# A change to a kernel

A Trainium2 kernel in raw Bass. Each change is traced through the code before it is run; then its result is given, and at the end why.

## The inputs

From the reference program:

~~~python
D_MODEL = 1024
BATCH = 1
SEQ = 256
DEPTH = 2
N_MIXERS = 2
POOL_WINDOWS = (2, 4, 8, 16)
N_POOL_GROUPS = len(POOL_WINDOWS)
POOL_GROUP_DIM = D_MODEL // N_POOL_GROUPS
HEAD_DIM = 64
N_HEADS = D_MODEL // HEAD_DIM
DIL_CONFIGS = ((128, 1), (512, 4), (2048, 16))
N_DIL_GROUPS = len(DIL_CONFIGS)
ATTN_WIDTH = N_HEADS * HEAD_DIM
QKV_WIDTH = N_DIL_GROUPS * 3 * ATTN_WIDTH
D_FF = 2816
MACARON_WEIGHT = 0.5
ALPHA = (2.0 * DEPTH) ** 0.25
BETA = (8.0 * DEPTH) ** -0.25
LN_EPS = 1e-5
MASK_VALUE = -1e30
CTX_LEN = 256
GRID_W = 64
EPS = 1e-6
N_MOD = 9
FNET_GROUPS = 4
FNET_GROUP_DIM = 128
FNET_DIM = FNET_GROUPS * FNET_GROUP_DIM
NA_HEADS = 8
NA_HEAD_DIM = 64
NA_DIM = NA_HEADS * NA_HEAD_DIM
NA_KH = 8
NA_KW = 16
AB_IN_DIM = FNET_DIM + 3 * NA_DIM
AB_OUT_DIM = FNET_DIM + NA_DIM
MLA_HEADS = 8
MLA_NOPE = 128
MLA_ROPE = 64
MLA_V = 128
MLA_Q_RANK = 384
MLA_KV_RANK = 128
MLA_IN_DIM = MLA_Q_RANK + MLA_KV_RANK + MLA_ROPE
ROPE_BASE = 10000.0
Q_BLOCK = 128
def setup_inputs(seed=0):
    out = dict(first_inputs(seed))
    for name, value in second_inputs(seed + 1).items():
        if name != "x":
            out[name + "_2"] = value
    return out
def setup_inputs(seed=0):
    import zlib
    import numpy as np
    out = dict(_drawn_inputs(seed))
    spreads = {}
    factors = {'norm_g_2': 8.0,
     'ab_rpb_2': 8.0,
     'mla_g_q_2': 8.0,
     'mla_g_kv_2': 24.094,
     'final_g_2': 7.884}
    for name, (base, spread) in spreads.items():
        noise = np.random.default_rng([zlib.crc32(name.encode()), seed]).standard_normal(out[name].shape)
        drawn = base * np.exp(spread * noise) if base else spread * noise
        out[name] = jnp.asarray(drawn.astype(out[name].dtype))
    for name, factor in factors.items():
        out[name] = (out[name] * factor).astype(out[name].dtype)
    return out
~~~

## The kernel

This version passes the check below. Parts that the changes do not touch are left out, as marked.

~~~python
from contextlib import ExitStack
import numpy as np
import concourse.bass as bass
from concourse import mybir
F32 = mybir.dt.float32
F32R = mybir.dt.float32r
ALU = mybir.AluOpType
ACT = mybir.ActivationFunctionType
AX_X = mybir.AxisListType.X
P = 128
S = 256
D = 1024
DC = D // P
F = 2816
FC = F // P
DEPTH = 2
# ... lines 17 to 22 left out
NA_HEADS = 8
# ... lines 24 to 27 left out
N_MOD = 9
MODC = N_MOD * DC
GRID_W = 64
GRID_H = S // GRID_W
RPB_H, RPB_W = 15, 31
UNIT = 2048
RAW_SLOTS = 4
SPLIT_SLOTS = 3
H_CHUNKS = 24
FAR = 1e32
class Engine:
    def __init__(self, sem):
        self.sem, self.count, self.queue, self.seen = sem, 0, [], {}
    def wait(self, *marks):
        for mark in marks:
            if isinstance(mark, list):
                self.wait(*mark)
            elif mark is not None and self.seen.get(mark[0].name, 0) < mark[1]:
                self.seen[mark[0].name] = mark[1]
                self.queue.append(lambda e, m=mark: e.wait_ge(m[0], m[1]))
    def run(self, op, *marks):
        self.wait(*marks)
        self.count += 1
        self.queue.append(lambda e: op(e).then_inc(self.sem, 1))
        return (self.sem, self.count)
    def quiet(self, op, *marks):
        self.wait(*marks)
        self.queue.append(op)
    def dma(self, out, in_, slot, *marks):
        self.wait(*marks)
        slot[1] += 16
        self.queue.append(lambda e: e.dma_start(out, in_).then_inc(slot[0], 16))
        return (slot[0], slot[1])
# ... lines 61 to 63 left out
def build_program(nc, a, out):
    with ExitStack() as ctx:
        place = [nc.sbuf_base + (-nc.sbuf_base) % 64]
        def at(name, shape, dtype, offset):
            return nc.alloc_sbuf_tensor_at(name, shape, dtype, offset=offset)
        def room(nbytes):
            here = place[0]
            place[0] += nbytes + (-nbytes) % 64
            assert place[0] <= nc.sbuf_usable_end, (place, nc.sbuf_usable_end)
            return here
        def sb(name, shape, dtype=F32):
            return at(name, shape, dtype, room(4 * int(np.prod(shape[1:]))))
        m = {}
        m["x"] = sb("x", [P, DC, 2 * S])
        m["in_hi"] = sb("in_hi", [P, DC, 2 * S], F32R)
        m["in_lo"] = sb("in_lo", [P, DC, 2 * S], F32R)
        base = room(4 * 2 * H_CHUNKS * S)
        m["h_hi"] = at("h_hi", [P, H_CHUNKS * S], F32R, base)
        m["h_lo"] = at("h_lo", [P, H_CHUNKS * S], F32R, base + 4 * H_CHUNKS * S)
        m["work"] = at("work", [P, 2 * H_CHUNKS * S], F32, base)
        m["raw"] = [sb(f"raw{i}", [P, UNIT]) for i in range(RAW_SLOTS)]
        m["hi"] = [sb(f"hi{i}", [P, UNIT], F32R) for i in range(SPLIT_SLOTS)]
        m["lo"] = [sb(f"lo{i}", [P, UNIT], F32R) for i in range(SPLIT_SLOTS)]
        base = room(4 * DC * 2 * S)
        m["tmp"] = at("tmp", [P, DC * 2 * S], F32, base)
        m["latent"] = at("latent", [P, 2560], F32R, base + 4 * 1536)
        m["const"] = sb("const", [P, 2048])
        m["ident"] = sb("ident", [P, P])
        m["mean_w"] = sb("mean_w", [P, P])
        m["stat"] = sb("stat", [P, 4, 2 * S])
# ... lines 94 to 104 stand in the diff
        for i in range(RAW_SLOTS):
            sems[f"raw{i}"] = ctx.enter_context(nc.semaphore(f"raw{i}_landed"))
        for n in ("consts", "rows", "tokens", "context", "table", "rpb", "bias", "out"):
            sems[n] = ctx.enter_context(nc.semaphore(f"{n}_landed"))
        plan = []
        Program(nc, a, out, m, sems, plan, True).emit()
        program = Program(nc, a, out, m, sems, plan, False)
# ... lines 112 to 116 left out
        block.vector(program.dve.play)
        block.tensor(program.pe.play)
class Program:
    def __init__(self, nc, a, out, m, sems, plan, dry):
        self.nc, self.a, self.out, self.m, self.plan, self.dry = nc, a, out, m, plan, dry
# ... lines 122 to 131 stand in the diff
        self.norm_added, self.norm_sum = {}, {}
        self.norming = None
        self.in_read = None
        self.h_read = None
# ... lines 136 to 179 stand in the diff
        assert self.bank_free[b] != "held"
        self.pe.wait(self.bank_free[b])
        self.bank_free[b] = "held"
        return b, self.m["banks"][b]
    def mm(self, out, lhs, rhs, start=True, stop=True, mark=False):
        op = lambda e: e.matmul(out, lhs, rhs, start=start, stop=stop)
        return self.pe.run(op) if mark else self.pe.quiet(op)
    def mm3(self, out, w, x, start, stop, mark=False):
        self.mm(out, w[0], x[0], start=start, stop=False)
        self.mm(out, w[0], x[1], start=False, stop=False)
        return self.mm(out, w[1], x[0], start=False, stop=stop, mark=mark)
    def transpose(self, out, in_, mark=False):
        n = in_.shape[0]
        op = lambda e: e.transpose(out, in_, self.m["ident"][0:n, 0:n])
        return self.pe.run(op) if mark else self.pe.quiet(op)
    def project(self, w_dram, n_out, x, N, evacuate, backwards=False):
        K = w_dram.shape[0] // P
        view = w_dram.rearrange("(k p) n -> p k n", p=P)
        width = min(2 * P, n_out)
        for c0 in sorted(range(0, n_out, width), reverse=backwards):
            if self.norming and N == 2 * S:
                unit, hi, lo = self.weights(view[:, :, c0:c0 + width], ahead=SPLIT_SLOTS - 1)
                taken = self.start_product(unit, hi, lo)
            else:
                unit, hi, lo = self.weights(view[:, :, c0:c0 + width])
                taken = self.product(unit, hi, lo, width, K, x, N, self.advance if self.norming else None)
            for i, (b, ps, mark) in enumerate(taken):
                evacuate(c0 // P + i, b, ps, mark)
        return mark
    def project_gated(self, w_dram, layer, slot):
        x, x0, x1 = (self.stage_in(t0, n) for t0, n in ((0, 2 * S), (0, S), (S, S)))
        view = w_dram.rearrange("(k p) n -> p k n", p=P)
        residual = self.add_gated(layer, slot, (0, 1))
        def add(d, b, ps, mark):
            self.bank_free[b] = residual(d, ps, mark)
        self.project(w_dram[:, 0:D - 2 * P], D - 2 * P, x, 2 * S, add)
        unit, hi, lo = self.weights(view[:, :, D - 2 * P:])
        for s in (0, 1):
            residual = self.add_gated(layer, slot, (s,))
            taken = self.open_banks(2 * P)
            marks = self.accumulate(hi, lo, taken, DC, (x0, x1)[s], 0, S,
                                    self.start_norm if s else None)
            self.in_read = marks[1]
            for j in (0, 1):
                self.bank_free[taken[j][2]] = residual(DC - 2 + j, taken[j][3], marks[j])
        self.used[unit] = marks[1]
        self.advance()
    def open_banks(self, width):
        return [(j, min(P, width - j)) + self.bank() for j in range(0, width, P)]
    def accumulate(self, hi, lo, taken, K, x, t0, n, midway=None):
        marks = []
        for k in range(K):
# ... lines 232 to 234 left out
            for j, w, b, ps in taken:
                mark = self.mm3(ps[0:w, t0:t0 + n], (hi[:, k, j:j + w], lo[:, k, j:j + w]), x_k,
                                k == 0, k == K - 1, mark=k == K - 1)
                if k == K - 1:
                    marks.append(mark)
        return marks
    def product(self, unit, hi, lo, width, K, x, N, midway=None):
        taken = self.open_banks(width)
        marks = self.accumulate(hi, lo, taken, K, x, 0, N, midway)
        self.used[unit] = marks[-1]
        return [(t[2], t[3], mark) for t, mark in zip(taken, marks)]
    def start_product(self, unit, hi, lo):
        taken = self.open_banks(2 * P)
        self.accumulate(hi, lo, taken, DC, self.stage_in(0, S), 0, S, self.advance)
        marks = self.accumulate(hi, lo, taken, DC, self.stage_in(S, S), S, S)
        self.used[unit] = marks[-1]
        return [(t[2], t[3], mark) for t, mark in zip(taken, marks)]
# ... lines 252 to 257 left out
    def stage_in(self, lo_t, n):
        hi, lo = self.m["in_hi"], self.m["in_lo"]
        streams = range(lo_t // S, (lo_t + n) // S)
        def chunk(k):
            ready = self.in_ready[k]
            self.pe.wait([ready[s] for s in streams] if isinstance(ready, dict) else ready)
            return hi[:, k, lo_t:lo_t + n], lo[:, k, lo_t:lo_t + n]
        return chunk
    def setup(self):
        m, a, act, dve, pe, sync, pool = self.m, self.a, self.act, self.dve, self.pe, self.sync, self.pool
        tok = m["tmp"][:, :].rearrange("p (s t d) -> p s t d", s=2, t=2)
# ... lines 269 to 274 stand in the diff
            [(0, "norm_g_2", 48), (48, "pool_scale", 8), (56, "final_g_2", 8), (64, "mla_g_q_2", 3),
             (67, "mla_g_kv_2", 1), (68, "c_2", 8), (76, "c_ctx_2", 8)],
            [(0, "ada_b_2.0", 72)],
            [(0, "ada_b_2.1", 72)],
        ]
        n_rows, landed = [], None
        for g, parts in enumerate(plan):
            for r0, name, n in parts:
                src = a[name]
                landed = act.dma(rows[r0:r0 + n, g * P:(g + 1) * P], src, self.slot["rows"])
            n_rows.append(r0 + n)
        self.context_landed = act.dma(tok[:, 1, :, :], a["ctx_2"].rearrange("b (t p) d -> p (b t) d", p=P),
                                      self.slot["context"])
        self.const_tables = act.dma(m["const"][:, :], a["k_block1"], self.slot["table"])
        pe.wait(consts)
        self.transpose_in(tok[:, 0], x_in, 0)
        pe.wait(landed)
        self.col = {}
        b, ps = self.bank()
        for g, n in enumerate(n_rows):
            mark = self.transpose(ps[:, g * P:g * P + n], rows[0:n, g * P:(g + 1) * P], mark=g == 3)
            for r0, name, k in plan[g]:
                self.col[name] = g * P + r0
        read = act.run(lambda e: e.activation(m["cols"][:, 0:96], ps[:, 0:96], ACT.Copy), mark)
        read = act.run(lambda e: e.activation(m["cols"][:, 128:212], ps[:, 128:212], ACT.Copy))
        for g in (2, 3):
            read = act.run(lambda e, g=g: e.activation(
                m["cols"][:, g * P:g * P + 72], ps[:, g * P:g * P + 72], ACT.Copy))
        self.bank_free[b] = read
# ... lines 304 to 321 stand in the diff
        for d in range(DC):
            b, ps = self.bank()
            for t in range(2):
                mark = self.transpose(ps[:, t * P:(t + 1) * P], tok[:, t, d * P:(d + 1) * P], mark=t == 1)
            x = m["x"][:, d, t0:t0 + S]
            done = self.dve.run(lambda e, x=x, ps=ps: e.tensor_copy(x, ps[:, 0:S]), mark)
            self.bank_free[b] = self.x_ready[stream * DC + d] = done
            if stream == 0:
                self.in_ready.append(self.split_act(d, t0, x, done))
        self.tmp_read = self.tmp_read + [mark]
    def split_act(self, d, t0, x, mark, n=S):
# ... lines 333 to 385 stand in the diff
        gate, up = (w.rearrange("(k p) n -> p k n", p=P) for w in (w_gate, w_up))
        down = w_down.rearrange("(f p) n -> p f n", p=P)
        h_hi, h_lo = (m[k][:, :].rearrange("p (f t) -> p f t", t=N) for k in ("h_hi", "h_lo"))
        room = H_CHUNKS * S // N
# ... lines 390 to 392 left out
        for first, last in groups:
            h_ready = {}
            for f0 in range(first, last, 2):
                products = start(gate[:, :, 0:2 * P], up[:, :, 0:2 * P]) if start and f0 == 0 else []
                for w in (gate, up)[len(products):]:
                    if self.norming:
                        unit, hi, lo = self.weights(w[:, :, 0:2 * P], ahead=SPLIT_SLOTS - 1)
                        products.append(self.start_product(unit, hi, lo))
# ... lines 401 to 408 stand in the diff
                    (bg, g, g_mark), (bu, u, u_mark) = products[0][f - f0], products[1][f - f0]
                    s = gates[:, f % 2, 0:N]
                    h32 = gates[:, 2 + f % 2, 0:N]
                    dh, dl = h_hi[:, f - first, :], h_lo[:, f - first, :]
                    slot_read = split_h[-2:-1] if len(split_h) > 1 else self.stat_read
                    silu = act.run(lambda e, s=s, g=g: e.activation(s, g[:, 0:N], ACT.Silu), g_mark,
                                   slot_read)
                    self.bank_free[bg] = silu
                    prod = dve.run(lambda e, s=s, u=u, o=h32: e.scalar_tensor_tensor(
                        o, s, 0.5, u[:, 0:N], ALU.mult, ALU.mult), silu, u_mark, slot_read)
                    self.bank_free[bu] = prod
                    hi_w = act.run(lambda e, o=dh, i=h32: e.activation(o, i, ACT.Copy), prod, self.h_read)
                    lo_w = dve.run(lambda e, o=dl, i=h32, h=dh: e.tensor_tensor(
# ... lines 422 to 429 stand in the diff
            if last == FC:
                act.quiet(lambda e: e.preload_act_table_set("natural_log_exp_and_others"))
            if before_down:
                before_down()
            parts = [(f, min(f + 8, last)) for f in range(first, last, 8)]
            by_stream = DC - 2 if N == 2 * S and last == FC else DC
            for d0 in range(0, by_stream, 2):
                taken = [self.bank(), self.bank()]
                for f0, f1 in parts:
                    unit, hi, lo = self.weights(down[:, f0:f1, d0 * P:d0 * P + 2 * P])
                    for d in range(2):
                        for f in range(f0, f1):
                            pe.wait(*h_ready[f])
                            mark = self.mm3(taken[d][1][:, 0:N],
                                            (hi[:, f - f0, d * P:d * P + P], lo[:, f - f0, d * P:d * P + P]),
                                            (h_hi[:, f - first, :], h_lo[:, f - first, :]),
                                            f == first, f == last - 1, mark=f == f1 - 1)
                        if f1 == last:
# ... lines 448 to 453 stand in the diff
                         for i, (f0, f1) in enumerate(parts)]
                for s in (0, 1):
                    taken = [self.bank(), self.bank()]
                    for (f0, f1), (unit, hi, lo) in zip(parts, units):
                        for d in range(2):
                            for f in range(f0, f1):
                                mark = self.mm3(
                                    taken[d][1][:, 0:S],
                                    (hi[:, f - f0, d * P:d * P + P], lo[:, f - f0, d * P:d * P + P]),
                                    [h[:, f - first, s * S:s * S + S] for h in (h_hi, h_lo)],
                                    f == first, f == last - 1, mark=f == f1 - 1)
                            if f1 == last:
                                b, ps = taken[d]
                                self.bank_free[b] = residual(by_stream + d, ps, mark, True, (s,))
                        if s == 1:
                            self.used[unit] = mark
                            if f0 == parts[0][0]:
# ... lines 471 to 473 left out
    def add_scaled(self, t0):
        def residual(d, ps, mark, last=True):
            x = self.m["x"][:, d, t0:t0 + S]
            done = self.dve.run(lambda e: e.scalar_tensor_tensor(
                x, x, ALPHA, ps[:, 0:S], ALU.mult, ALU.add), mark, self.x_ready[d])
            self.x_ready[d] = done
            self.feed_norm(d)
            return done
        return residual
    def add_gated(self, layer, slot, streams):
        def residual(d, ps, mark, last=True, part=streams):
            for s in part:
                x = self.m["x"][:, d, s * S:s * S + S]
                gate = self.m["mod"][:, layer, slot * DC + d, s:s + 1]
                p = ps[:, (s - part[0]) * S:(s - part[0] + 1) * S]
                done = self.dve.run(lambda e, x=x, g=gate, p=p: e.scalar_tensor_tensor(
                    x, p, g, x, ALU.mult, ALU.add), mark, self.x_ready[s * DC + d], self.mod_ready[layer])
                self.x_ready[s * DC + d] = done
            if last:
                self.feed_norm(d, part)
            return done
        return residual
    def norm_of(self, kind, streams=(0,), norming=None):
        self.norm = (kind, streams, norming)
    def feed_norm(self, d, streams=(0,)):
        m, act, dve = self.m, self.act, self.dve
        kind, all_streams, _ = self.norm
        t0, N = streams[0] * S, S * len(streams)
# ... lines 502 to 504 left out
        added_before = [self.norm_added.get(s) for s in streams]
        if kind == "rms":
            total = tmp[:, 0, t0:t0 + N]
            free = [self.tmp_read, self.norm_chunk_read.get(d)]
            added = act.run(lambda e: e.activation(tmp[:, d, t0:t0 + N], x[:, d, :], ACT.Square), ready, free)
            if d:
                added = dve.run(lambda e: e.tensor_tensor(total, total, tmp[:, d, t0:t0 + N], ALU.add), added,
                                added_before)
        elif d:
            total = tmp[:, 0, S:2 * S]
            first = x[:, 0, :] if d == 1 else total
            added = dve.run(lambda e: e.tensor_tensor(total, first, x[:, d, :], ALU.add), ready,
# ... lines 517 to 523 left out
    def mean_of(self, stream, total):
        b, ps = self.bank()
        self.pe.wait(self.norm_added[stream], self.mean_ready)
        mark = self.mm(ps[:, 0:S], self.m["mean_w"][:, :], total, mark=True)
        self.norm_sum[stream] = (b, ps, mark)
        self.norm_chunk_read = {}
    def inv_root(self, b, ps, N, mark, factor, eps, silu_next=False, t0=0, meanwhile=None):
# ... lines 531 to 534 left out
        self.bank_free[b] = var
# ... lines 536 to 544 left out
    def layer_norm(self, index, permuted=False, split=True, meanwhile=None):
# ... lines 546 to 549 left out
        b, ps, mark = self.norm_sum[0]
        b2, ps2 = self.bank()
        step = 2
        for r0 in range(0, DC, step):
            r = slice(r0, r0 + step)
            mean = ps[:, 0:S][:, None, :].broadcast_to([P, step, S])
# ... lines 556 to 558 left out
            pe.wait(sq)
# ... lines 560 to 562 left out
        self.bank_free[b] = sub
# ... lines 564 to 569 left out
        for d in range(DC):
            gain = m["cols"][:, self.col["ln_gain"] + index * DC + d:][:, 0:1]
            bias = m["cols"][:, self.col["ln_bias"] + index * DC + d:][:, 0:1]
# ... lines 573 to 635 left out
    def rms_both(self, layer, i, shift, scale):
# ... lines 637 to 641 left out
        b, ps, mark0 = self.norm_sum[0]
# ... lines 643 to 649 left out
        b, ps, mark1 = self.norm_sum[1]
# ... lines 651 to 653 left out
        done = self.rms_chunks(layer, shift, 1, range(DC), ready, root1, mark1)
        self.stat_read = self.tmp_read = [done]
    def rms_mod(self, layer, i, shift, scale, s=0, silu_next=True):
        gained = self.rms_gain(layer, i, scale)
        b, ps, mark = self.norm_sum[s]
# ... lines 659 to 661 left out
        done = self.rms_chunks(layer, shift, s, range(DC), self.in_ready, root, mark, gained)
        self.stat_read = self.tmp_read = [done]
    def pool_mixer(self):
# ... lines 665 to 668 left out
        mean = m["work"][:, 0:0 + 2 * S]
# ... lines 670 to 681 left out
        for g in reversed(range(4)):
            stat = m["stat"][:, g % 2, :].rearrange("p (d t) -> p d t", d=2)
            src, half = padded[:, 2 * g:2 * g + 2, :], 1
            n = W
            step = zero
            for i in range(g + 1):
                n -= half
                dst = sums[:, i % 2, :, 0:n]
                step = dve.run(lambda e, d=dst, s=src, n=n, h=half: e.tensor_tensor(
                    d, s[:, :, 0:n], s[:, :, h:h + n], ALU.add), step, u_ready[2 * g + 1])
                src, half = sums[:, i % 2], half * 2
# ... lines 693 to 695 left out
            step = dve.run(lambda e, s=src, f=first, inv=inv, o=stat: e.tensor_tensor(
                o, s[:, :, f:f + S], inv, ALU.mult), step, self.const_tables, prev[g % 2])
            step = dve.run(lambda e, u=u, o=stat: e.tensor_tensor(o, o, u, ALU.subtract), step)
# ... lines 699 to 705 left out
        view = a["pool_w_group"][0].rearrange("g (c p) e -> p (g c) e", p=P)
        unit, whi, wlo = self.weights(view)
        y_ready = {}
        for e_ in reversed(range(DC)):
            g, j = e_ // 2, (e_ % 2) * P
            pe.wait(mixed_ready[g])
# ... lines 712 to 725 left out
        self.used[unit] = mark
        self.stat_read = [y_ready[0]]
        residual = self.add_scaled(0)
        def add(d, b, ps, mark):
            self.bank_free[b] = residual(d, ps, mark)
        def y(k):
            pe.wait(y_ready[k])
            return h_hi[:, DC + k, :], h_lo[:, DC + k, :]
        self.h_read = self.project(a["pool_w_out"][0], D, y, S, add)
    def attend(self, items):
# ... lines 736 to 739 left out
        for step in range(n_items + 2):
# ... lines 741 to 761 left out
            if 1 <= step <= n_items:
# ... lines 763 to 767 left out
                pe.wait(s["exp"])
# ... lines 769 to 775 left out
            if step >= 2:
# ... lines 777 to 781 left out
                pe.wait(s["back"], it.get("ready"))
# ... lines 783 to 791 left out
    def turn_rows(self, rows, n_tiles, chunk0, n_chunks, ready):
        m, act, dve, pe = self.m, self.act, self.dve, self.pe
        N = n_tiles * P
        pe.wait(ready)
        marks = []
# ... lines 797 to 813 left out
        view = w_dram.rearrange("(k p) n -> p k n", p=P)
        width = min(UNIT // K, 512, n)
        done = []
# ... lines 817 to 833 left out
    def dilated_mixer(self):
# ... lines 835 to 844 left out
        for hq in range(HEADS // 4):
# ... lines 846 to 865 left out
            pe.wait(*ready)
# ... lines 867 to 892 left out
        residual = self.add_scaled(0)
# ... lines 894 to 908 left out
        src = self.a["ab_rpb_2"][0].rearrange("h r c -> (h r) c")
# ... lines 910 to 916 left out
    def na_bias_loads(self):
        bias = self.m["work"][:, 8192:8192 + 4096].rearrange("p (h t n) -> p h t n", h=NA_HEADS, t=2)
        self.na_bias, scratch, free = bias, self.a["scratch"], self.h_read
        self.sync.wait(self.rpb_stored)
        for h in range(NA_HEADS):
            for qr in range(GRID_H):
                row = h * RPB_H + RPB_H // 2 - qr
                src = bass.AP(scratch.tensor, row * GRID_W * P + GRID_W - 1,
                              [[P - 1, GRID_W], [GRID_W * P, GRID_H], [1, GRID_W]])
                p0 = (qr % 2) * GRID_W
                dst = bias[p0:p0 + GRID_W, h, qr // 2, :].rearrange("p (r c) -> p r c", r=GRID_H)
# ... lines 928 to 930 left out
    def mask_na_bias(self):
        m, bias = self.m, self.na_bias
# ... lines 933 to 936 left out
    def fourier_na_mixer(self, layer):
        m, act, dve, pe, a = self.m, self.act, self.dve, self.pe, self.a
        w_in = a["ab_w_in_2"][0]
        N = 2 * S
# ... lines 941 to 945 left out
        def keeper(name, dst, factor=1.0):
# ... lines 947 to 955 left out
        pe.wait(ready["u"], self.const_tables)
# ... lines 957 to 964 left out
        for c0, name, dst, factor in ((512, "q", qT, HEAD ** -0.5), (1024, "k", kT, 1.0)):
# ... lines 966 to 970 left out
        pe.wait(spec_ready)
# ... lines 972 to 986 left out
        pe.wait(ready["q"], ready["k"], v_done)
        items = []
        for t in range(4):
            for h in range(NA_HEADS):
# ... lines 991 to 995 left out
                def bias(o, ps, marks, h=h, t=t):
# ... lines 997 to 1003 left out
        done, summed = self.attend(items)
# ... lines 1005 to 1008 left out
    def mla_mixer(self, layer):
        m, act, dve, pe, a = self.m, self.act, self.dve, self.pe, self.a
        N = 2 * S
# ... lines 1012 to 1045 left out
        pe.wait(ready["kr"], tables)
# ... lines 1047 to 1051 left out
        self.bank_free[b2] = r0
        r1 = dve.run(lambda e: e.tensor_copy(kr[:, S:N], both[:, S:N]), m1, m2)
        r2 = dve.run(lambda e: e.tensor_tensor(kr[:, 0:S], both[:, 0:S], cos, ALU.mult))
        self.bank_free[b1] = r2
        kr_done = dve.run(lambda e: e.tensor_tensor(kr[:, 0:S], kr[:, 0:S], spare[:, 0:S], ALU.add), r0, r2)
        sq = m["tmp"][:, 1536:2560]
        def latent_norm(chunks, n, width, gain, his, los, marks):
            b, ps = self.bank()
            for d, c in enumerate(chunks):
                q = work[:, 7680 + d * n:7680 + (d + 1) * n]
                s = act.run(lambda e, q=q, c=c: e.activation(q, c, ACT.Square), marks[d], h_free)
                pe.wait(s)
# ... lines 1064 to 1075 left out
        kv_ready, mark = latent_norm([ckv], N, P, self.col["mla_g_kv_2"], [ckv_hi], [ckv_lo], [ready["kv"]])
        h_free = [h_free, mark]
        q_ready, mark = latent_norm([cq[:, c, :] for c in range(3)], S, Q_RANK, self.col["mla_g_q_2"],
                                    [cq_hi[:, c, :] for c in range(3)], [cq_lo[:, c, :] for c in range(3)],
                                    [ready[c] for c in range(3)])
        self.h_read = [h_free, mark]
        w_uq = a["mla_w_uq_2"][0].rearrange("(k p) n -> p k n", p=P)
        pe.wait(q_ready)
        for j in range(MLA_HEADS // 2):
            cols = w_uq[:, :, j * 384:(j + 1) * 384]
            heads = [cols[:, k, :].rearrange("p (h c) -> p h c", h=2) for k in range(3)]
            unit, hi, lo = self.weights(cols, [(k * 384 + first, heads[k][:, :, c0:c1]) for k in range(3)
                                               for first, c0, c1 in ((0, 0, NOPE), (2 * NOPE, NOPE, 192))])
            for part in range(3):
# ... lines 1090 to 1098 left out
                else:
                    raw = spare[:, 0:S]
                    c1 = act.run(lambda e, ps=ps: e.activation(raw, ps[:, 0:S], ACT.Copy), mark, kr_done)
                    self.bank_free[b] = c1
                    pe.wait(c1)
# ... lines 1104 to 1108 left out
                    d2 = dve.run(lambda e, o=o: e.tensor_tensor(o, raw, cos, ALU.mult), c1)
                    kr_done = dve.run(lambda e, o=o, t=t: e.tensor_tensor(o, o, t, ALU.add), d1, d2)
            self.used[unit] = mark
        unit, hi, lo = self.weights(a["mla_w_uk_2"][0].rearrange("(k p) n -> p k n", p=P))
        pe.wait(kv_ready)
        for h in range(MLA_HEADS):
            b, ps = self.bank()
            w = [t[:, 0, h * P:(h + 1) * P] for t in (hi, lo)]
            mark = self.mm3(ps[:, 0:N], w, (ckv_hi, ckv_lo), True, True, mark=True)
            kn_done = act.run(lambda e, ps=ps, h=h: e.activation(kn[:, h, :], ps[:, 0:N], ACT.Copy), mark)
            self.bank_free[b] = kn_done
        self.used[unit] = mark
        v_done, mark = self.value_rows(a["mla_w_uv_2"][0], lambda k: (ckv_hi, ckv_lo), 4,
                                       lambda t: v[:, t, :])
        self.tmp_read = [mark, kv_ready, q_ready]
        rows = m["tmp"][:, 0:2048].rearrange("p (t n) -> p t n", t=2)
        pe.wait(q_done, kn_done, v_done, kr_done)
        items = []
        for t in range(2):
            for h in range(MLA_HEADS):
                r = (h % 2) * ROPE
                def scores(ps, h=h, r=r, t=t):
                    self.mm(ps[:, 0:N], qn[:, h, t * P:(t + 1) * P], kn[:, h, :], True, False)
                    return self.mm(ps[:, 0:N], qr[r:r + ROPE, h // 2, t * P:(t + 1) * P],
                                   kr[r:r + ROPE, :], False, True, mark=True)
                items.append(dict(
                    n=N, scores=scores, bias=None, scale=float((NOPE + ROPE) ** -0.5), width=P,
                    values=[v[:, k, h * P:(h + 1) * P] for k in range(4)],
                    o=rows[:, t, h * P:(h + 1) * P]))
        done, summed = self.attend(items)
        self.h_read = summed
        turned = self.turn_rows(lambda t: rows[:, t, :], 2, 0, DC, done)
        residual = self.add_gated(layer, 5, (0,))
        def add(d, b, ps, mark):
            self.bank_free[b] = residual(d, ps, mark)
        self.in_ready = turned
        self.in_read = self.project(a["mla_w_o_2"][0], D, self.stage_in(0, S), S, add)
    def finish(self):
        m, dve, act, pe = self.m, self.dve, self.act, self.pe
        b, ps, mark = self.norm_sum[0]
# ... lines 1149 to 1152 left out
        for d in range(DC):
            x, g = m["x"][:, d, 0:S], m["cols"][:, g0 + d:g0 + d + 1]
            n = dve.run(lambda e, x=x, g=g: e.scalar_tensor_tensor(x, x, g, y, ALU.mult, ALU.mult), root)
            pe.wait(n)
            b, ps = self.bank()
# ... lines 1158 to 1160 left out
            done = act.run(lambda e, o=o, ps=ps: e.activation(
                o, ps[:, 0:S].rearrange("p (t n) -> p t n", t=2), ACT.Copy), mark, self.h_read)
            self.bank_free[b] = done
        self.sync.wait(self.sync.dma(out, rows, self.slot["out"], done))
    def emit(self):
        a = self.a
        self.setup()
        both = (0, 1)
        for i in range(DEPTH):
            w = [a[f"ffn1_w_{k}"][i] for k in ("gate", "up", "down")]
            extra = None
            if i == 0:
# ... lines 1173 to 1179 stand in the diff
            else:
                self.dilated_mixer()
# ... lines 1182 to 1191 stand in the diff
            self.norm_of("rms", both, self.rms_both(layer, 1, 3, 4))
            self.ffn(*w, 2 * S, self.add_gated(layer, 2, both),
                     start=self.first_products if layer == 0 else None)
            if last:
                self.norm_of("rms")
# ... lines 1197 to 1201 left out
                self.fourier_na_mixer(layer)
                self.const_read = [self.h_read, self.dve_mark()]
                self.norm_of("rms", both, self.rms_both(layer + 1, 0, 0, 1))
            streams = (0,) if last else both
            w = [a[f"ffn_w_{k}_2"][layer, 1] for k in ("gate", "up", "down")]
# ... lines 1207 to 1215 stand in the diff
        self.rms_mod(0, 0, 0, 1, s=1, silu_next=False)
        self.norm = norm
    def first_products(self, gate, up):
        norm = self.norm
        latents, context = self.stage_in(0, S), self.stage_in(S, S)
        units, banks, products = [], [], []
        def context_product(w, ahead):
            units.append(self.weights(w, ahead=ahead))
            banks.append(self.open_banks(2 * P))
            self.accumulate(*units[-1][1:], banks[-1], DC, context, S, S)
        context_product(gate, 2)
        self.load_mixer_tables()
        self.norm_of("rms")
        self.layer_norm(DEPTH * 3 - 1, split=False, meanwhile=lambda: context_product(up, 1))
        self.rms_mod(0, 0, 0, 1)
        self.split_until(self.taken + 1)
        for (unit, hi, lo), taken in zip(units, banks):
            marks = self.accumulate(hi, lo, taken, DC, latents, 0, S)
            self.used[unit] = marks[-1]
            self.split_until(self.taken + 1 + len(products))
            products.append([(t[2], t[3], mark) for t, mark in zip(taken, marks)])
# ... lines 1237 to 1240 left out
def tables():
# ... lines 1242 to 1244 left out
    for w in (2, 4, 8, 16):
        lo, hi = np.clip(t - w // 2, 0, S), np.clip(t + w // 2, 0, S)
        inverse.append(1.0 / (hi - lo))
# ... lines 1248 to 1254 left out
    for i in range(2):
        r = slice(i * P, (i + 1) * P)
        tiles.append(np.concatenate([d0[r], d1[r, r], d2[r, r]], axis=1))
# ... lines 1258 to 1269 left out
    row, colf = (t // GRID_W).astype(f32), (t % GRID_W).astype(f32)
    ar, ac = row[:, None] * inv[None], colf[:, None] * inv[None]
# ... lines 1272 to 1293 left out
def build(nc, shapes):
# ... lines 1295 to 1297 left out
    a["scratch"] = nc.dram_tensor("rpb_rows", (NA_HEADS * RPB_H, GRID_W, P), F32, kind="Internal").ap()
# ... lines 1299 to 1301 left out
    for layer in range(DEPTH):
# ... lines 1303 to 1315 left out
~~~

## The check

Each version is built for the chip and then run in the instruction-level simulator with its race detector on. The run must end, and the outputs must be finite and agree with the reference within bounds. A version can fail by a data race, a semaphore race, a deadlock, NaN or inf, wrong values, a read of memory that it has not written, or a refusal by the build. The simulator fills memory that was never written with NaN and refuses most reads of bytes that still belong to an earlier tile.

## Change 1, to the kernel above

~~~diff
--- before.py
+++ after.py
@@ -94,11 +94,11 @@
         m["cols"] = sb("cols", [P, 512])
         m["mod"] = sb("mod", [P, DEPTH, MODC, 2])
         m["gain"] = sb("gain", [P, DC, 2])
-        m["c_split"] = sb("c_split", [P, DC, 4], F32R)
         m["c_silu"] = sb("c_silu", [P, DC, 2])
         m["soft"] = sb("soft", [P, 4, 4])
         m["rpb"] = sb("rpb", [NA_HEADS * RPB_H, P])
-        m["ada_row"] = sb("ada_row", [4, 512])
+        m["ada_acc"] = sb("ada_acc", [P, 2, 512])
+        m["ones"] = sb("ones", [P, 1])
         m["banks"] = [ctx.enter_context(nc.psum_tensor(f"bank{i}", [P, 512], F32)) for i in range(8)]
         names = "pe act dve pool sync".split()
         sems = {n: ctx.enter_context(nc.semaphore(f"{n}_done")) for n in names}
@@ -122,10 +122,13 @@
         self.pe, self.act, self.dve, self.pool, self.sync = (
             Engine(sems[n]) for n in ("pe", "act", "dve", "pool", "sync"))
         self.slot = {n: [sems[n], 0] for n in sems}
-        self.loaded = self.split = self.taken = 0
-        self.raw_landed, self.hi_done, self.lo_done, self.used = {}, {}, {}, {}
+        self.loaded = self.at = self.split = self.taken = 0
+        self.raw_landed, self.raw_read, self.hi_done, self.lo_done, self.used = {}, {}, {}, {}, {}
         self.next_bank, self.bank_free = 0, [None] * 8
-        self.ada_blocks, self.ada_pending = [], None
+        self.ada_halves = [(layer, n, half) for layer in range(DEPTH) for n in range(N_MOD * D // 512)
+                           for half in range(2)]
+        self.ada_period, self.ada_ticks = 3, 0
+        self.ada_done, self.ada_summed, self.mod_ready = {}, None, [None] * DEPTH
         self.x_ready = [None] * (2 * DC)
         self.in_ready = []
         self.norm, self.norm_chunk_read = None, {}
@@ -136,44 +139,46 @@
         self.tmp_read = []
         self.stat_read = []
     def load_unit(self, i):
-        parts, A, B = self.plan[i]
-        before = i - RAW_SLOTS
-        marks = [self.hi_done[before], self.lo_done[before]] if before >= 0 else []
+        parts = self.plan[i][0]
         for first, src in parts:
             n = src.shape[1] * src.shape[2]
             dst = self.m["raw"][i % RAW_SLOTS][:, first:first + n].rearrange("p (a b) -> p a b", b=src.shape[2])
-            self.raw_landed[i] = self.sync.dma(dst, src, self.slot[f"raw{i % RAW_SLOTS}"], *marks)
-    def split_unit(self, i):
-        _, A, B = self.plan[i]
-        n, s = A * B, i % SPLIT_SLOTS
+            self.raw_landed[i] = self.sync.dma(dst, src, self.slot[f"raw{i % RAW_SLOTS}"],
+                                               self.raw_read.get(i - RAW_SLOTS))
+    def split_unit(self, i, j):
+        n, s = self.plan[i][1] * self.plan[i][2], j % SPLIT_SLOTS
         raw, hi, lo = self.m["raw"][i % RAW_SLOTS], self.m["hi"][s], self.m["lo"][s]
-        before = self.used[i - SPLIT_SLOTS] if i >= SPLIT_SLOTS else None
-        self.hi_done[i] = self.act.run(
+        before = self.used[j - SPLIT_SLOTS] if j >= SPLIT_SLOTS else None
+        self.hi_done[j] = self.act.run(
             lambda e: e.activation(hi[:, 0:n], raw[:, 0:n], ACT.Copy), self.raw_landed[i], before)
-        self.lo_done[i] = self.dve.run(
+        self.lo_done[j] = self.dve.run(
             lambda e: e.tensor_tensor(lo[:, 0:n], raw[:, 0:n], hi[:, 0:n].bitcast(F32), ALU.subtract),
-            self.raw_landed[i], self.hi_done[i], before)
+            self.raw_landed[i], self.hi_done[j], before)
+        self.raw_read[i] = [self.hi_done[j], self.lo_done[j]]
+    def split_until(self, end):
+        while not self.dry and self.split < end and self.at < len(self.plan):
+            while self.loaded < min(self.at + RAW_SLOTS, len(self.plan)):
+                self.load_unit(self.loaded)
+                self.loaded += 1
+            if self.plan[self.at][3]:
+                self.ada_products(self.at, *self.plan[self.at][3])
+            else:
+                self.split_unit(self.at, self.split)
+                self.split += 1
+            self.at += 1
     def weights(self, src, parts=None, ahead=SPLIT_SLOTS):
         A, B = src.shape[1], src.shape[2]
         assert A * B <= UNIT and src.shape[0] == P
-        i = self.taken
+        j = self.taken
         self.taken += 1
         if self.dry:
-            self.plan.append((parts or [(0, src)], A, B))
+            self.plan.append((parts or [(0, src)], A, B, None))
         else:
-            assert self.plan[i][1:] == (A, B)
-            self.split_until(i + ahead)
-            self.pe.wait(self.hi_done[i], self.lo_done[i])
-        s = i % SPLIT_SLOTS
+            self.split_until(j + ahead)
+            self.pe.wait(self.hi_done[j], self.lo_done[j])
+        s = j % SPLIT_SLOTS
         hi, lo = (self.m[k][s][:, 0:A * B].rearrange("p (a b) -> p a b", a=A) for k in ("hi", "lo"))
-        return i, hi, lo
-    def split_until(self, end):
-        while not self.dry and self.split < min(end, len(self.plan)):
-            while self.loaded < min(self.split + RAW_SLOTS, len(self.plan)):
-                self.load_unit(self.loaded)
-                self.loaded += 1
-            self.split_unit(self.split)
-            self.split += 1
+        return j, hi, lo
     def bank(self):
         b = self.next_bank
         self.next_bank = (b + 1) % 8
@@ -269,6 +274,7 @@
         consts = sync.dma(m["ident"][:, :], a["k_ident"], self.slot["consts"])
         x_in = sync.dma(tok[:, 0, :, :], a["x"].rearrange("b (t p) d -> p (b t) d", p=P), self.slot["tokens"])
         mean = dve.run(lambda e: e.memset(m["mean_w"][:, :], 1.0 / D))
+        mean = dve.run(lambda e: e.memset(m["ones"][:, :], 1.0))
         rows = m["work"]
         plan = [
             [(0, "ln_gain", 48), (48, "ln_bias", 48)],
@@ -304,18 +310,10 @@
         self.cols_ready = read
         c0 = self.col["c_2"]
         c_view = m["cols"][:, c0:c0 + 16].rearrange("p (v d) -> p d v", v=2)
-        silu = act.run(lambda e: e.activation(m["c_silu"][:, :, :], c_view, ACT.Silu), read)
-        hi = act.run(lambda e: e.activation(m["c_split"][:, :, 0:2], m["c_silu"][:, :, :], ACT.Copy), silu)
-        self.c_ready = dve.run(lambda e: e.tensor_tensor(
-            m["c_split"][:, :, 2:4], m["c_silu"][:, :, :], m["c_split"][:, :, 0:2].bitcast(F32),
-            ALU.subtract), hi)
+        self.c_ready = act.run(lambda e: e.activation(m["c_silu"][:, :, :], c_view, ACT.Silu), read)
         self.load_rpb()
         self.mean_ready = mean
         self.h_read = mark
-        self.ada_blocks = [(layer, n) for layer in range(DEPTH) for n in range(N_MOD * D // 512)]
-        self.ada_bank = None
-        self.ada_free = None
-        self.mod_ready = [None] * DEPTH
     def transpose_in(self, tok, landed, stream):
         m, t0 = self.m, stream * S
         self.pe.wait(landed)
@@ -333,53 +331,45 @@
         hi, lo = (self.m[k][:, d, t0:t0 + n] for k in ("in_hi", "in_lo"))
         h = self.act.run(lambda e: e.activation(hi, x, ACT.Copy), mark, self.in_read)
         return self.dve.run(lambda e: e.tensor_tensor(lo, x, hi.bitcast(F32), ALU.subtract), h)
-    def ada_step(self):
-        m, pe, act, dve = self.m, self.pe, self.act, self.dve
-        if self.ada_bank is None:
-            if not self.ada_blocks:
-                return
-            self.ada_at, self.ada_bank = self.ada_blocks.pop(0), self.bank()
-            half = 0
-        else:
-            half = 1
-        (layer, n), (b, ps) = self.ada_at, self.ada_bank
-        view = self.a["ada_w_2"][layer].rearrange("(k p) n -> p k n", p=P)
-        pe.wait(self.c_ready)
-        unit, hi, lo = self.weights(view[:, 4 * half:4 * half + 4, 512 * n:512 * n + 512])
+    def ada_tick(self):
+        self.ada_ticks += 1
+        if not self.ada_halves or self.ada_ticks % self.ada_period:
+            return
+        layer, n, half = self.ada_halves.pop(0)
+        if self.dry:
+            view = self.a["ada_w_2"][layer].rearrange("(k p) n -> p k n", p=P)
+            src = view[:, 4 * half:4 * half + 4, 512 * n:512 * n + 512]
+            self.plan.append(([(0, src)], 4, 512, (layer, n, half)))
+        if half:
+            self.ada_sum(layer, n)
+    def ada_products(self, i, layer, n, half):
+        m, acc = self.m, self.m["ada_acc"]
+        raw = m["raw"][i % RAW_SLOTS][:, :].rearrange("p (k n) -> p k n", k=4)
         for k in range(4):
-            c = m["c_split"][:, 4 * half + k, :]
-            last = half == 1 and k == 3
-            self.mm(ps[0:4, :], c, hi[:, k, :], start=half == 0 and k == 0, stop=False)
-            mark = self.mm(ps[0:4, :], c, lo[:, k, :], start=False, stop=last, mark=k == 3)
-        self.used[unit] = mark
-        if half == 0:
-            return
-        self.ada_bank = None
-        self.finish_ada()
-        row = m["ada_row"]
-        copied = act.run(lambda e: e.activation(row[:, :], ps[0:4, :], ACT.Copy), mark, self.ada_free)
-        self.bank_free[b] = copied
-        self.ada_pending = (layer, n, row, copied)
-    def finish_ada(self):
-        if self.ada_pending is None:
-            return
-        m, dve = self.m, self.dve
-        layer, n, row, copied = self.ada_pending
-        self.ada_pending = None
-        self.pe.wait(copied)
+            for c in range(2):
+                o, w, factor = acc[:, c, :], raw[:, k, :], m["c_silu"][:, 4 * half + k, c:c + 1]
+                if half == k == 0:
+                    op = lambda e, o=o, w=w, f=factor: e.tensor_scalar(o, w, f, None, ALU.mult)
+                else:
+                    op = lambda e, o=o, w=w, f=factor: e.scalar_tensor_tensor(o, w, f, o, ALU.mult, ALU.add)
+                mark = self.dve.run(op, self.raw_landed[i], self.c_ready, self.ada_summed)
+        self.raw_read[i] = self.ada_done[layer, n, half] = mark
+    def ada_sum(self, layer, n):
+        m, acc = self.m, self.m["ada_acc"]
+        self.pe.wait(self.ada_done.get((layer, n, 1)), self.mean_ready)
         b, ps = self.bank()
         for j in range(4):
-            mark = self.transpose(ps[:, 4 * j:4 * j + 4], row[:, j * P:(j + 1) * P], mark=j == 3)
-        self.ada_free = mark
-        v = ps[:, 0:16].rearrange("p (j c) -> p j c", c=4)
-        mod = m["mod"][:, layer, 4 * n:4 * n + 4, :]
+            for c in range(2):
+                mark = self.mm(ps[:, 2 * j + c:2 * j + c + 1], acc[:, c, j * P:(j + 1) * P],
+                               m["ones"][:, 0:1], mark=j == 3 and c == 1)
+        self.ada_summed = mark
         bias = self.col[f"ada_b_2.{layer}"] + 4 * n
         bias = m["cols"][:, bias:bias + 4][:, :, None].broadcast_to([P, 4, 2])
-        one = dve.run(lambda e: e.tensor_tensor(mod, v[:, :, 0:2], bias, ALU.add), mark, self.cols_ready)
-        two = dve.run(lambda e: e.tensor_tensor(mod, v[:, :, 2:4], mod, ALU.add), one)
-        self.bank_free[b] = two
-        self.mod_ready[layer] = two
-    def ffn(self, w_gate, w_up, w_down, N, residual, ada=False, extra=None, before_down=None,
+        done = self.dve.run(lambda e: e.tensor_tensor(
+            m["mod"][:, layer, 4 * n:4 * n + 4, :], ps[:, 0:8].rearrange("p (j c) -> p j c", c=2), bias,
+            ALU.add), mark, self.cols_ready)
+        self.bank_free[b] = self.mod_ready[layer] = done
+    def ffn(self, w_gate, w_up, w_down, N, residual, extra=None, before_down=None,
             start=None):
         m, act, dve, pe = self.m, self.act, self.dve, self.pe
         x = self.stage_in(0, N)
@@ -401,8 +391,7 @@
                         continue
                     unit, hi, lo = self.weights(w[:, :, f0 * P:f0 * P + 2 * P])
                     products.append(self.product(unit, hi, lo, 2 * P, DC, x, N))
-                    if ada and w is gate:
-                        self.ada_step()
+                    self.ada_tick()
                 mark = products[1][1][2]
                 self.in_read = mark
                 for f in (f0, f0 + 1):
@@ -422,8 +411,6 @@
                         o, i, h.bitcast(F32), ALU.subtract), hi_w, self.h_read)
                     split_h.append(lo_w)
                     h_ready[f] = [hi_w, lo_w]
-                if ada:
-                    self.ada_step()
                 if extra and f0 == 4:
                     extra()
             self.stat_read = split_h[-1:]
@@ -448,6 +435,7 @@
                             b, ps = taken[d]
                             self.bank_free[b] = residual(d0 + d, ps, mark, last == FC)
                     self.used[unit] = mark
+                    self.ada_tick()
             if by_stream < DC:
                 parts = [(first, last - 7), (last - 7, last)]
                 units = [self.weights(down[:, f0:f1, by_stream * P:], ahead=SPLIT_SLOTS - i)
@@ -1173,7 +1161,7 @@
                 tok = self.m["tmp"][:, 2048:4096].rearrange("p (t d) -> p t d", t=2)
                 extra = lambda: self.transpose_in(tok, self.context_landed, 1)
             self.norm_of("ln")
-            self.ffn(*w, S, self.add_scaled(0), ada=True, extra=extra)
+            self.ffn(*w, S, self.add_scaled(0), extra=extra)
             self.layer_norm(i * 3, permuted=i == 1)
             if i == 0:
                 self.pool_mixer()
@@ -1182,10 +1170,11 @@
                 self.const_read = self.dve_mark()
             self.layer_norm(i * 3 + 1)
             w = [a[f"ffn2_w_{k}"][i] for k in ("gate", "up", "down")]
-            self.ffn(*w, S, self.add_scaled(0), ada=True,
+            self.ffn(*w, S, self.add_scaled(0),
                      before_down=self.first_context_norm if i == DEPTH - 1 else None)
             if i < DEPTH - 1:
                 self.layer_norm(i * 3 + 2)
+        self.ada_period = 2
         for layer in range(DEPTH):
             last = layer == DEPTH - 1
             w = [a[f"ffn_w_{k}_2"][layer, 0] for k in ("gate", "up", "down")]
@@ -1207,9 +1196,7 @@
             self.ffn(*w, S * len(streams), self.add_gated(layer, 8, streams))
         self.finish()
     def first_context_norm(self):
-        while self.ada_blocks or self.ada_bank:
-            self.ada_step()
-        self.finish_ada()
+        assert self.ada_halves[0][0] == 1
         norm, self.norm = self.norm, ("rms", (1,), None)
         for d in range(DC):
             self.feed_norm(d, (1,))
~~~

### Trace

1. The hunks, in order.
 - Allocations: `c_split` and `ada_row` go; `ada_acc` [P,2,512] and `ones` [P,1] come.
 - `__init__`: new counter `at`, dict `raw_read`, list `ada_halves` (2 layers × 18 × 2 = 72), `ada_period` 3.
 - Loader: plan entries become 4-tuples. Raw slots are indexed by plan position i, hi/lo slots by weight count j. `split_until` handles both kinds.
 - Setup: a memset of `ones`; `c_ready` is now the ACT Silu mark.
 - `ada_tick`, `ada_products` (DVE, raw slot into `ada_acc`) and `ada_sum` (PE, one bank, then DVE into `mod`) replace `ada_step`/`finish_ada`.
 - `ffn`: ticks after gate/up units and after down units.
 - `emit`: period 2 for the second stack. `first_context_norm` asserts that layer 0 is finished.

2. Space. Per partition: x, in_hi, in_lo 49152; h 49152; raw 32768; hi/lo 49152; tmp 16384; const 8192; ident and mean_w 1024; stat 8192; cols 2048; mod 1152; gain, c_silu and soft 192; rpb 512. That is 217920. Before, 128 + 2048 more gave 220096. Now 4096 + 64 more gives 222080, against 229376 physical bytes. The passing sum already exceeds 208 KiB, so that reserve is not taken whole here. The margin is 7296 bytes less `sbuf_base`, whose value is not printed; nothing shows a refusal.

3. Is a raw slot reloaded before its readers finish? `load_unit(i)` waits `raw_read.get(i - RAW_SLOTS)`. Loads run to `at + 3`, so i−4 ≤ at−1, which is already processed. For a split, `raw_read` is the list [hi, lo]; for an ada entry it is the last DVE mark. The key therefore exists at every load from i = 4 on. i = 0..3 wait on nothing, as the slots are fresh.

4. Can `ada_sum` run before its products are emitted, given that `.get` would return None? The entry stands right after weight unit j in the plan. Ticked gate/up and down units use the default `ahead` of 3, so `split_until(j+3)` handles unit j, the entry, j+1 and j+2. The entry is processed before the tick. The `ahead=1` call is in `first_products`, which never ticks. The key is present.

5. Can the next block's half 0 overwrite `ada_acc` before PE reads it? At period 2 the next entry follows unit j+2. `weights(j)` stops once split equals j+3, before that entry. It is handled in `weights(j+1)`, after the tick at j set `ada_summed`. At period 3 it comes later still. The first op waits `self.ada_summed`, so this write-after-read is ordered.

6. Tick counts. One latent FFN has 22 gate/up units (20 if the first pair takes the norming path) and 4 × 3 = 12 down units, if its 22 chunks form one group; the group line is left out. Before `first_context_norm`: at least 34+32+32+20 = 118 ticks, hence 39 halves, past 36; at most 124, hence 41. The assertion holds. Those last 12 down units bring at least 130 ticks, or 43 halves. At N=512 each FFN gives about 34 ticks, so two add about 34 halves, past 72. Layer 1 is filled.

7. Operands of `ada_sum`. lhs is `acc[:, c, j*P:(j+1)*P]` fp32 [128,128], rhs is `ones` [128,1], and the outputs are eight single columns in one bank. Each matmul is its own start/stop group. The Trainium skill says a first matmul clears bits and not data, so the earlier columns survive. `mean_ready` is the second memset's mark, so `ones` is written first. The bank comes through `bank()`, with two to four others held out of eight. DVE reads it after `mark`, and `bank_free` takes that mark. This part is sound.

8. Removed waits: `pe.wait(self.c_ready)` goes along with the PE use of `c_split`. Every `ada_products` op on DVE now passes `self.c_ready` itself as a mark, so `c_silu` is covered.

9. The DVE chain in `ada_products`, half 0. The ops in order are:
 - k=0, c=0: write `acc[:,0]`, after waits on raw_landed, c_ready, ada_summed.
 - k=0, c=1: write `acc[:,1]`.
 - k=1, c=0: `scalar_tensor_tensor(o, w, f, o, ...)`, reads and rewrites `acc[:,0]`.
 - and so on to k=3.
 Which wait orders op 3 after op 1? The marks are `self.raw_landed[i], self.c_ready, self.ada_summed`: a DMA, an ACT and a PE mark. After op 1 all three are in `seen`, so ops 2 to 8 queue no wait at all. `mark` is overwritten each trip and never passed back. No DVE-semaphore wait stands between op 1 and op 3.

10. Does the engine's order close it? The Trainium skill states that the flush between Vector ops is not a data-visibility fence and that a same-engine read-after-write needs a semaphore. It also reports that one intervening op removed staleness in its measurement, and op 2 does intervene. That is an observation about stale bytes on the chip; the accesses still have no semaphore order between them. Everywhere printed, the kernel supplies such a wait for a DVE-to-DVE chain: `added_before` in `feed_norm`, `self.x_ready[d]` in the residuals, `d1, d2` before `kr_done`, and the removed `one` before `two`. The new chain alone lacks it.

11. Half 1, k=0, c=0 reads what half 0 left. Its marks again name no DVE mark. Later DVE waits such as a residual's `x_ready` may cover it by accident, and the final PE wait on `ada_done` covers only the PE read. The pairs inside one unit have no such cover: all eight ops are emitted back to back. This occurs at the first ada entry and in all 72 units.

12. Weighing. Slot reuse, plan order, tick counts, PSUM and operand shapes hold on the printed lines. All waits name events emitted earlier, so no cycle appears. The fault ranked first is the unwaited read-modify-write of `ada_acc` between k and k+1, present on every schedule. The race detector is expected to report it in the first `ada_products`. The remaining doubt is whether the detector takes same-engine order, with one op between, as enough.

Verdict before the run: it fails with a data race (chance of passing: 27 in 100).

### Result

The version failed with a data race.

~~~text
RaceCondition: Single-core race (core 0)
READ(ada_acc_77) without proper synchronization with prior op WRITE(ada_acc_77) which is DVE instruction #23, but this READ is only synchronized with DVE instructions through #19.
Prior Instruction I-4318 : DVE TensorScalarPtr wait:S[raw3_landed]>=16 out=[dt.float32@ada_acc_77_set:[[1024, 128], [1, 512]]] in=[dt.float32@raw3_58_set:[[2048, 128], [1, 512]], dt.float32@c_silu_74_set:[[16, 128], [1, 1]]] op0=AluOpType.mult reverse0=False op1=AluOpType.bypass reverse1=False apply_transpose=False is_tensor_scalar_addr=False is_scalar_tensor_tensor=False is_tensor_tensor_scan=False negate_second_output=False  update:S[dve_done]++1
Current Instruction I-4320 : DVE TensorScalarPtr out=[dt.float32@ada_acc_77_set:[[1024, 128], [1, 512]]] in=[dt.float32@raw3_58_set+512:[[2048, 128], [1, 512]], dt.float32@c_silu_74_set+2:[[16, 128], [1, 1]], dt.float32@ada_acc_77_set:[[1024, 128], [1, 512]]] op0=AluOpType.mult reverse0=False op1=AluOpType.add reverse1=False apply_transpose=False is_tensor_scalar_addr=False is_scalar_tensor_tensor=True is_tensor_tensor_scan=False negate_second_output=False  update:S[dve_done]++1
~~~

## Trying a fix

Step 9 found it: WRITE #23, I-4318, is the k=0, c=0 product, and I-4320 the k=1, c=0 read of `ada_acc`; waits reach only #19. Each column needs its preceding DVE mark, kept across units so that step 11's half 1 is covered too.

~~~diff
--- before.py
+++ after.py
@@ -130,4 +130,5 @@
         self.ada_period, self.ada_ticks = 3, 0
         self.ada_done, self.ada_summed, self.mod_ready = {}, None, [None] * DEPTH
+        self.ada_added = [None, None]
         self.x_ready = [None] * (2 * DC)
         self.in_ready = []
@@ -353,5 +354,6 @@
                 else:
                     op = lambda e, o=o, w=w, f=factor: e.scalar_tensor_tensor(o, w, f, o, ALU.mult, ALU.add)
-                mark = self.dve.run(op, self.raw_landed[i], self.c_ready, self.ada_summed)
+                mark = self.dve.run(op, self.raw_landed[i], self.c_ready, self.ada_summed, self.ada_added[c])
+                self.ada_added[c] = mark
         self.raw_read[i] = self.ada_done[layer, n, half] = mark
     def ada_sum(self, layer, n):
~~~

Every product now waits for the last DVE op on its own column, inside a unit and from half 0 to half 1. These marks belong to earlier DVE instructions, so they add no cycle, and no memory or bank is added. The remaining risk is a second fault hidden behind this early one: left-out code that leaned on a removed wait, or the eight single-column matmuls in one bank. The printed lines show neither. Chance of passing: 86 in 100.

The patched version passed the check.

The pass confirms the missing same-column order as the fault and shows no second one in the simulator; it was not run on a chip. The patch cures it. "Every product now waits" is too wide: at the first entry both k=0 products find `None` in `ada_added`. It gives up issuing a product before the preceding one on its column has completed. The mark carried into a new block repeats order that `ada_summed` already gives.

## Why change 1 failed

The rule comes from the message: a DVE read must be synchronized with the prior DVE write, by a wait or an explicit drain that covers it, even on one engine. Before the change the products formed no such chain, since they accumulated in PSUM on the tensor engine; the one DVE pair there, `one` before `two`, had its wait. Harm on a chip is unclear and not run: staleness went away with one intervening DVE op in the skill page's measurement, and the c=1 op intervenes.

The trace in hindsight. Steps 9 and 11 decided it and hold; step 11 placed the fault at the first ada entry, as reported. Recounted: 222080 bytes with 7296 to spare before `sbuf_base` is taken off; 118 to 124 ticks giving 39 to 41 halves; at least 130 ticks giving at least 43. Step 6 rested on the left-out group line. Step 7's "two to four others held" is too narrow, though harmlessly so: at the tick after the last part of a down pair, the residual has already released both banks of that pair. Its "`bank_free` takes that mark" is true only of `done`, the mark of the DVE read, and not of the PE mark named `mark`. Step 9 lists a wait on `ada_summed`, which at the first entry is still `None` and queues nothing; its conclusion stands. Step 12's doubt is settled for the checker: one op between does not count as order. The patched version leaves slot reuse, plan order, bank use and space as traced, and the simulator raised no objection to them.

To carry over. When an accumulation moves from PSUM matmuls to read-modify-write ops on the Vector engine, check that a wait, direct or through another engine's mark, or an explicit drain orders each op after the op that last wrote its accumulator, including across split halves, because this checker does not take queue order or an op in between as synchronization.
